# Layer-0 windowed attention pipeline: when gate tiles are loaded, when the softmax normaliser is transposed, and how deep the output tile is buffered

A Trainium2 kernel in Tile, reviewed for correctness before it was run.

## The reference

~~~python
import jax, jax.numpy as jnp
from jax import lax
import numpy as np
D_MODEL = 1024
BATCH = 1
SEQ = 2048
DEPTH = 2
GRID_W = 64
CTX_LEN = 256
N_MIXERS = 2
BLK = 128
WINDOW = 128
ROPE_BASE = 10000.0
EPS = 1e-6
NEG_INF = -1e30
A_HEADS = 16
A_KV_HEADS = 4
A_GROUP = A_HEADS // A_KV_HEADS
A_HEAD_DIM = 64
A_WIDTH = A_HEADS * A_HEAD_DIM
A_KV_WIDTH = A_KV_HEADS * A_HEAD_DIM
A_IN = A_WIDTH + 2 * A_KV_WIDTH + A_WIDTH
B_HEADS = 16
B_NOPE = 64
B_ROPE = 32
B_V = 64
B_Q_RANK = 256
B_KV_RANK = 128
B_WIDTH = B_HEADS * B_V
B_IN = B_Q_RANK + B_KV_RANK + B_ROPE + B_WIDTH
kernel_name = "hybrid_swa_sink_mla_dit_prefix"
def rmsnorm(x, g):
    xf = x.astype(jnp.float32)
    y = xf * lax.rsqrt(jnp.mean(xf * xf, axis=-1, keepdims=True) + EPS)
    return (y * g.astype(jnp.float32)).astype(x.dtype)
def axial_rope_tables(n_tokens, rot_dim, dtype):
    n_rows = n_tokens // GRID_W
    row = jnp.broadcast_to(jnp.arange(n_rows)[:, None], (n_rows, GRID_W)).reshape(-1)
    col = jnp.broadcast_to(jnp.arange(GRID_W)[None, :], (n_rows, GRID_W)).reshape(-1)
    nf = rot_dim // 4
    inv = ROPE_BASE ** (-jnp.arange(nf, dtype=jnp.float32) / nf)
    ar = row.astype(jnp.float32)[:, None] * inv
    ac = col.astype(jnp.float32)[:, None] * inv
    ang = jnp.concatenate([ar, ar, ac, ac], axis=-1)
    return jnp.cos(ang).astype(dtype), jnp.sin(ang).astype(dtype)
def apply_rope(x, cos, sin):
    a1, a2, b1, b2 = jnp.split(x, 4, axis=-1)
    rot = jnp.concatenate([-a2, a1, -b2, b1], axis=-1)
    shp = (x.shape[1],) + (1,) * (x.ndim - 3) + (x.shape[-1],)
    return x * cos.reshape(shp) + rot * sin.reshape(shp)
def modulate(x, g, shift, scale):
    return rmsnorm(x, g) * (1 + scale) + shift
def mixer_a(h, hc, w_in, sinks, w_o, cos, sin, ctx_out):
    bsz, S, _ = h.shape
    dt = h.dtype
    q, k, v, g = jnp.split(h @ w_in, [A_WIDTH, A_WIDTH + A_KV_WIDTH, A_WIDTH + 2 * A_KV_WIDTH], axis=-1)
    q = apply_rope(q.reshape(bsz, S, A_KV_HEADS, A_GROUP, A_HEAD_DIM), cos, sin)
    k = apply_rope(k.reshape(bsz, S, A_KV_HEADS, A_HEAD_DIM), cos, sin)
    v = v.reshape(bsz, S, A_KV_HEADS, A_HEAD_DIM)
    kvc = hc @ w_in[:, A_WIDTH:A_WIDTH + 2 * A_KV_WIDTH]
    kc, vc = jnp.split(kvc.reshape(bsz, -1, 2 * A_KV_HEADS, A_HEAD_DIM), 2, axis=2)
    sink_logit = sinks.astype(jnp.float32).reshape(A_KV_HEADS, A_GROUP)
    scale = A_HEAD_DIM ** -0.5
    kp = jnp.pad(k, ((0, 0), (BLK, BLK), (0, 0), (0, 0)))
    vp = jnp.pad(v, ((0, 0), (BLK, BLK), (0, 0), (0, 0)))
    def block(i):
        qs = lax.dynamic_slice_in_dim(q, i * BLK, BLK, axis=1)
        ks = lax.dynamic_slice_in_dim(kp, i * BLK, 3 * BLK, axis=1)
        vs = lax.dynamic_slice_in_dim(vp, i * BLK, 3 * BLK, axis=1)
        q_pos = i * BLK + jnp.arange(BLK)
        k_pos = (i - 1) * BLK + jnp.arange(3 * BLK)
        valid = (jnp.abs(q_pos[:, None] - k_pos[None, :]) <= WINDOW) & (k_pos >= 0)[None, :] & (k_pos < S)[None, :]
        s_loc = jnp.einsum('bqhgd,bkhd->bhgqk', qs, ks).astype(jnp.float32) * scale
        s_loc = jnp.where(valid, s_loc, NEG_INF)
        s_ctx = jnp.einsum('bqhgd,bkhd->bhgqk', qs, kc).astype(jnp.float32) * scale
        sink = jnp.broadcast_to(sink_logit[None, :, :, None, None], s_loc.shape[:-1] + (1,))
        p = jax.nn.softmax(jnp.concatenate([s_loc, s_ctx, sink], axis=-1), axis=-1).astype(dt)
        n_loc = 3 * BLK
        return (jnp.einsum('bhgqk,bkhd->bqhgd', p[..., :n_loc], vs)
                + jnp.einsum('bhgqk,bkhd->bqhgd', p[..., n_loc:-1], vc))
    o = lax.map(block, jnp.arange(S // BLK))
    o = jnp.moveaxis(o, 0, 1).reshape(bsz, S, A_WIDTH)
    y = (o * jax.nn.silu(g)) @ w_o
    if not ctx_out:
        return y, None
    C = hc.shape[1]
    qc = (hc @ w_in[:, :A_WIDTH]).reshape(bsz, C, A_KV_HEADS, A_GROUP, A_HEAD_DIM)
    gc = hc @ w_in[:, A_WIDTH + 2 * A_KV_WIDTH:]
    s = jnp.einsum('bqhgd,bkhd->bhgqk', qc, kc).astype(jnp.float32) * scale
    sink = jnp.broadcast_to(sink_logit[None, :, :, None, None], s.shape[:-1] + (1,))
    p = jax.nn.softmax(jnp.concatenate([s, sink], axis=-1), axis=-1)[..., :-1].astype(dt)
    oc = jnp.einsum('bhgqk,bkhd->bqhgd', p, vc).reshape(bsz, C, A_WIDTH)
    yc = (oc * jax.nn.silu(gc)) @ w_o
    return y, yc
def mixer_b(h, hc, w_in, q_norm_g, w_uq, kv_norm_g, w_ukv, w_o, cos, sin, ctx_out):
    bsz, S, _ = h.shape
    C = hc.shape[1]
    dt = h.dtype
    splits = [B_Q_RANK, B_Q_RANK + B_KV_RANK, B_Q_RANK + B_KV_RANK + B_ROPE]
    cq, ckv, kr, g = jnp.split(h @ w_in, splits, axis=-1)
    q = (rmsnorm(cq, q_norm_g) @ w_uq).reshape(bsz, S, B_HEADS, B_NOPE + B_ROPE)
    qn, qr = q[..., :B_NOPE], apply_rope(q[..., B_NOPE:], cos, sin)
    kv = (rmsnorm(ckv, kv_norm_g) @ w_ukv).reshape(bsz, S, B_HEADS, B_NOPE + B_V)
    kn, v = kv[..., :B_NOPE], kv[..., B_NOPE:]
    kr = apply_rope(kr, cos, sin)
    ckv_c, kr_c = jnp.split(hc @ w_in[:, B_Q_RANK:splits[2]], [B_KV_RANK], axis=-1)
    kv_c = (rmsnorm(ckv_c, kv_norm_g) @ w_ukv).reshape(bsz, C, B_HEADS, B_NOPE + B_V)
    kn_c, v_c = kv_c[..., :B_NOPE], kv_c[..., B_NOPE:]
    kn_all = jnp.concatenate([kn_c, kn], axis=1)
    kr_all = jnp.concatenate([kr_c, kr], axis=1)
    v_all = jnp.concatenate([v_c, v], axis=1)
    scale = (B_NOPE + B_ROPE) ** -0.5
    def block(i):
        qn_b = lax.dynamic_slice_in_dim(qn, i * BLK, BLK, axis=1)
        qr_b = lax.dynamic_slice_in_dim(qr, i * BLK, BLK, axis=1)
        s = (jnp.einsum('bqhd,bkhd->bhqk', qn_b, kn_all)
             + jnp.einsum('bqhr,bkr->bhqk', qr_b, kr_all)).astype(jnp.float32) * scale
        p = jax.nn.softmax(s, axis=-1).astype(dt)
        return jnp.einsum('bhqk,bkhd->bqhd', p, v_all)
    o = lax.map(block, jnp.arange(S // BLK))
    o = jnp.moveaxis(o, 0, 1).reshape(bsz, S, B_WIDTH)
    y = (o * jax.nn.silu(g)) @ w_o
    if not ctx_out:
        return y, None
    qc = (rmsnorm(hc @ w_in[:, :B_Q_RANK], q_norm_g) @ w_uq).reshape(bsz, C, B_HEADS, B_NOPE + B_ROPE)
    gc = hc @ w_in[:, splits[2]:]
    s = (jnp.einsum('bqhd,bkhd->bhqk', qc[..., :B_NOPE], kn_c)
         + jnp.einsum('bqhr,bkr->bhqk', qc[..., B_NOPE:], kr_c)).astype(jnp.float32) * scale
    p = jax.nn.softmax(s, axis=-1).astype(dt)
    oc = jnp.einsum('bhqk,bkhd->bqhd', p, v_c).reshape(bsz, C, B_WIDTH)
    yc = (oc * jax.nn.silu(gc)) @ w_o
    return y, yc
def setup_inputs(seed: int = 0) -> dict:
    key = jax.random.key(seed)
    ks = jax.random.split(key, 24)
    f = jnp.float32
    D = D_MODEL
    def w(k, shape, fan_in):
        return jax.random.normal(k, shape, f) * fan_in ** -0.5
    def gain(k, n):
        return 1.0 + 0.02 * jax.random.normal(k, (n,), f)
    return {
        "x": jax.random.normal(ks[0], (BATCH, SEQ, D), f),
        "c": jax.random.normal(ks[1], (BATCH, D), f),
        "ctx": jax.random.normal(ks[2], (BATCH, CTX_LEN, D), f),
        "c_ctx": jax.random.normal(ks[3], (D,), f),
        "norm_g_0": gain(ks[4], D),
        "ada_w_0": w(ks[5], (D, 3 * D), D),
        "ada_b_0": 0.02 * jax.random.normal(ks[6], (3 * D,), f),
        "a_w_in_0": w(ks[7], (D, A_IN), D),
        "a_sinks_0": 0.5 * jax.random.normal(ks[8], (A_HEADS,), f),
        "a_w_o_0": w(ks[9], (A_WIDTH, D), A_WIDTH),
        "norm_g_1": gain(ks[10], D),
        "ada_w_1": w(ks[11], (D, 3 * D), D),
        "ada_b_1": 0.02 * jax.random.normal(ks[12], (3 * D,), f),
        "b_w_in_1": w(ks[13], (D, B_IN), D),
        "b_q_norm_1": gain(ks[14], B_Q_RANK),
        "b_w_uq_1": w(ks[15], (B_Q_RANK, B_HEADS * (B_NOPE + B_ROPE)), B_Q_RANK),
        "b_kv_norm_1": gain(ks[16], B_KV_RANK),
        "b_w_ukv_1": w(ks[17], (B_KV_RANK, B_HEADS * (B_NOPE + B_V)), B_KV_RANK),
        "b_w_o_1": w(ks[18], (B_WIDTH, D), B_WIDTH),
        "final_g": gain(ks[19], D),
    }
def reference(x, c, ctx, c_ctx, norm_g_0, ada_w_0, ada_b_0, a_w_in_0, a_sinks_0, a_w_o_0,
              norm_g_1, ada_w_1, ada_b_1, b_w_in_1, b_q_norm_1, b_w_uq_1, b_kv_norm_1,
              b_w_ukv_1, b_w_o_1, final_g):
    S = x.shape[1]
    cos_a, sin_a = axial_rope_tables(S, A_HEAD_DIM, x.dtype)
    cos_b, sin_b = axial_rope_tables(S, B_ROPE, x.dtype)
    layers = [
        (norm_g_0, ada_w_0, ada_b_0, (a_w_in_0, a_sinks_0, a_w_o_0)),
        (norm_g_1, ada_w_1, ada_b_1, (b_w_in_1, b_q_norm_1, b_w_uq_1, b_kv_norm_1, b_w_ukv_1, b_w_o_1)),
    ]
    for i in range(DEPTH):
        g_norm, ada_w, ada_b, mp = layers[i]
        last = i == DEPTH - 1
        shift, scale, gate = jnp.split(jax.nn.silu(c) @ ada_w + ada_b, 3, axis=-1)
        shift_c, scale_c, gate_c = jnp.split(jax.nn.silu(c_ctx) @ ada_w + ada_b, 3, axis=-1)
        h = modulate(x, g_norm, shift[:, None], scale[:, None])
        hc = modulate(ctx, g_norm, shift_c, scale_c)
        if i % N_MIXERS == 0:
            y, yc = mixer_a(h, hc, *mp, cos_a, sin_a, not last)
        else:
            y, yc = mixer_b(h, hc, *mp, cos_b, sin_b, not last)
        x = x + gate[:, None] * y
        if not last:
            ctx = ctx + gate_c * yc
    return rmsnorm(x, final_g)
_drawn_inputs = setup_inputs
def setup_inputs(seed=0):
    import zlib
    import numpy as np
    out = dict(_drawn_inputs(seed))
    spreads = {}
    factors = {'norm_g_0': 8.0,
     'ada_b_0': 3.583,
     'a_sinks_0': 8.0,
     'norm_g_1': 8.0,
     'ada_b_1': 4.819,
     'b_q_norm_1': 8.0,
     'b_kv_norm_1': 8.0,
     'final_g': 2.824}
    for name, (base, spread) in spreads.items():
        noise = np.random.default_rng([zlib.crc32(name.encode()), seed]).standard_normal(out[name].shape)
        drawn = base * np.exp(spread * noise) if base else spread * noise
        out[name] = __import__('jax').numpy.asarray(drawn.astype(out[name].dtype))
    for name, factor in factors.items():
        out[name] = (out[name] * factor).astype(out[name].dtype)
    return out
~~~

## The kernel before

This version deadlocked:

~~~text
DeadlockException: Deadlock detected!
Tile gt_6366 (needed by I-6367, InstDMACopy from kernel.py::35) is waiting for a slot of tag 'gt' (without tag= or offset=, a tile's tag is its name) of pool 'a2v' (bufs=4); all of that tag's slots are held by gt_6150, gt_6186, gt_6235, gt_6298.
Tile pT_6292 (needed by I-6293, InstMatmult from kernel.py::506) is waiting for a slot of tag 'pT' (without tag= or offset=, a tile's tag is its name) of pool 'a2pt' (bufs=2); all of that tag's slots are held by pT_6264, pT_6270.
If the tiles on a line above must be live at the same time, raise bufs= for their tag or give some of them another tag.
  line 1351, in kernel: with _tile.TileContext(nc, schedule_with_timeline_sim=True) as tc:
~~~

Parts that the change does not touch are left out, as marked.

~~~python
from contextlib import ExitStack
import concourse.bass as bass
import concourse.tile as tile
from concourse import mybir
from concourse.masks import make_identity
from concourse._compat import with_exitstack
F32 = mybir.dt.float32
F32R = mybir.dt.float32r
F16 = mybir.dt.float16
BF16 = mybir.dt.bfloat16
AF = mybir.ActivationFunctionType
ALU = mybir.AluOpType
AX = mybir.AxisListType
PSUM = bass.MemoryType.PSUM
DRAM = bass.MemoryType.DRAM
D = 1024
KT = 8
S = 2048
C = 256
T = S + C
NT = T // 128
NC_ = C // 128
EPS = 1e-6
PS = 15.0 * 0.6931471805599453
ET = mybir.EngineType
ORDERED = {ET.PE, ET.Activation, ET.DVE, ET.Pool}
@with_exitstack
def body(ctx: ExitStack, tc: tile.TileContext, x, c, ctxt, c_ctx, norm_g_0, ada_w_0, ada_b_0,
# ... lines 29 to 31 left out
    V, A, G, PE = nc.vector, nc.scalar, nc.gpsimd, nc.tensor
# ... lines 33 to 35 left out
    def mk(name, bufs=1, side="left", space=None):
        return tc.alloc_tile_pool(name=name, bufs=bufs, side=side, reuse_waits="tile",
# ... lines 38 to 41 left out
    const = ctx.enter_context(tc.tile_pool(name="const", bufs=1))
    dram = ctx.enter_context(tc.tile_pool(name="dram", bufs=1, space=DRAM))
    def dtile(name, shape, dt=F32):
        return dram.tile(shape, dt, name=name, tag=name)
    ident = const.tile([128, 128], F32, name="ident", tag="ident")
    make_identity(nc, ident)
    mhalf = const.tile([128, 1], F32, name="mhalf", tag="mhalf")
    V.memset(mhalf, -0.5)
    vsc = const.tile([128, 1], F32, name="vsc", tag="vsc")
    vinv = const.tile([128, 1], F32, name="vinv", tag="vinv")
# ... lines 52 to 63 left out
    def rstd(pool, ss, n, name):
        ms = pool.tile([128, 1], F32, name=name + "m", tag=name + "m")
        V.tensor_scalar(out=ms, in0=ss, scalar1=1.0 / n, scalar2=EPS, op0=ALU.mult, op1=ALU.add)
        r0 = pool.tile([128, 1], F32, name=name + "r", tag=name + "r")
        G.tensor_tensor(out=r0, in0=ms, in1=mhalf, op=ALU.pow)
        t = pool.tile([128, 1], F32, name=name + "t", tag=name + "t")
# ... lines 70 to 77 left out
    silT = const.tile([128, 16], F32, name="silT", tag="silT")
    ada_d = [dtile(f"adad{i}", [2, 3, D]) for i in range(2)]
    cols_1 = const.tile([128, 2, 2, KT], F32, name="cols1", tag="cols1")
    cols_0 = const.tile([128, 2, KT, 2], F32, name="cols0", tag="cols0")
# ... lines 82 to 94 left out
    def bank():
        return pst_1.tile([128, 4, 128], F32, name="pt", tag="pt")
    def cond(pool):
        cs = pool.tile([16, 128], F32, name="cs", tag="cs", bufs=1)
# ... lines 99 to 105 left out
        both, upper = [pool.tile([128, KT, 4], F32R, name=nm, tag=nm) for nm in ("silB", "silU")]
# ... lines 107 to 112 left out
    def rows_0(pool):
        b = pool.tile([4, 4, 512], F32, name="brow", tag="brow")
        g = pool.tile([4, 2, 512], F32, name="grow", tag="grow")
        one = pool.tile([4, 1], F32, name="one", tag="one")
# ... lines 117 to 122 left out
    def ada0(n, w, sils, rows):
# ... lines 124 to 129 left out
        for k in range(KT):
            H = wp_1.tile([128, 512], F32R, name="wH", tag="wH")
            L = wp_1.tile([128, 512], F32R, name="wL", tag="wL")
# ... lines 133 to 149 left out
    ones = x_1.tile([128, 1], F32R, name="ones", tag="ones", bufs=1)
    V.tensor_scalar(out=ones, in0=ident[:, 0:1], scalar1=0.0, scalar2=1.0, op0=ALU.mult, op1=ALU.add)
    def ada1(layer, n):
# ... lines 153 to 156 left out
        acc = [x_1.tile([128, 512], F32, name=f"adacc{s}", tag=f"adacc{s}", bufs=1) for s in conds]
        for k in range(KT):
            w = x_1.tile([128, 512], F32, name="adw", tag="wraw", bufs=6)
# ... lines 160 to 166 left out
        rows = x_1.tile([1, 2, 512], F32, name="adrow", tag="adrow", bufs=1)
# ... lines 168 to 170 left out
        for s in conds:
            p = bank().rearrange("p a b -> p (a b)")
            H = x_1.tile([128, 512], F32R, name="adaccH", tag="adaccH", bufs=1)
            L = x_1.tile([128, 512], F32R, name="adaccL", tag="wraw", bufs=6)
# ... lines 175 to 183 left out
    vmx = work_1.tile([128, 2, NT], F32, name="vmx", tag="vmx", bufs=1)
    def value_scale():
        m = small_1.tile([128, 2], F32, name="vm", tag="vm", bufs=1)
# ... lines 187 to 192 left out
        r = small_1.tile([1, 128], F32, name="vr", tag="vr", bufs=1)
# ... lines 194 to 201 left out
    def modulated(g):
        xs = []
        def load(j):
            xt = work_1.tile([128, D], F32, name="xt", tag="xt", bufs=3)
            dma(out=xt, in_=tok_src(3 * g + j))
            xs.append(xt)
            if j == 2:
                tabs[g] = work_1.tile([128, 2, 384], F32, name="csa", tag="csa", bufs=3)
                dma(out=tabs[g], in_=rot_a[:, :, g * 384:(g + 1) * 384])
        def norm(j):
            ss = small_1.tile([128, 1], F32, name="ss", tag="ss")
            xr = work_1.tile([128, D], F32, name="xr", tag="xr", bufs=3)
# ... lines 214 to 217 left out
        def turned(k):
            if k == 0:
                hts[g] = [hp_1.tile([128, KT, 384], F32R, name=nm, tag=nm) for nm in ("hH", "hL")]
# ... lines 221 to 225 left out
            tmp = work_1.tile([128, 384], F32, name="tmp", tag="tmp")
# ... lines 227 to 233 left out
    COLS = (1024, 0, 512, 1536, 2048)
    ws = {}
    def weights(wi, ks, first=False):
        res = ws.setdefault(wi, {})
        for k in ks:
            raw = x_1.tile([128, 512], F32, name="wraw", tag="wraw", bufs=6)
            dma(out=raw, in_=a_w_in[k * 128:(k + 1) * 128, COLS[wi]:COLS[wi] + 512])
            H = wp_1.tile([128, 512], F32R, name="wH", tag="wH")
            L = wp_1.tile([128, 512], F32R, name="wL", tag="wL")
# ... lines 243 to 263 left out
    def block(wi, g, c0):
# ... lines 265 to 267 left out
        p = psm_1.tile([128, 512], F32, name="pm", tag="pm")
# ... lines 269 to 273 left out
    def heads(wi, g, u):
        ps_ = []
        def fin():
            cs_, sn = [tabs[g][:, i, :] for i in range(2)]
            t = [work_1.tile([128, 2, 384], F32, name=f"rt{i}", tag=f"rt{i}") for i in range(2)]
# ... lines 279 to 283 left out
            H = work_1.tile([128, 2, 384], F32R, name="qH", tag="qH")
            L = work_1.tile([128, 2, 384], F32R, name="qL", tag="qL")
# ... lines 286 to 301 left out
    def values(g, j):
# ... lines 303 to 306 left out
        p = psm_1.tile([128, 512], F32, name="pm", tag="pm")[:, 0:256]
# ... lines 308 to 311 left out
        vv = work_1.tile([128, 256], F32, name="vv", tag="vv")
# ... lines 313 to 316 left out
    def gate_part(wi, g, cb):
        p = block(wi, g, cb * 128)
        gs = x_1.tile([128, 384], F32, name="gs", tag="gs")
# ... lines 320 to 330 left out
    zero = pool.tile([128, 2 * KT], F32, name="zero", tag="zero")
# ... lines 332 to 334 left out
    for i in range(4):
        a = hp_1.tile([128, KT, 384], F32R, name="adaw", tag=("hH", "hL")[i % 2]).bitcast(F32)
# ... lines 337 to 349 left out
    ADA = ({1: [(0, 4), (0, 5)], 2: [(1, 2), (1, 3)], 3: [(1, 0)]}, {1: [(1, 1)], 2: [(1, 4)], 3: [(1, 5)]})
    for hf in range(2):
        g0 = 3 * hf
        for wi in range(5 - hf):
# ... lines 354 to 367 left out
            if hf == 1 and wi == 2:
                rows_1 = small_1.tile([32, 128], F32, name="arows", tag="arows", bufs=1)
# ... lines 370 to 374 left out
    close(pst_1, small_1, work_1)
    late2_2 = mk("a2v", 2)
    w0p_2 = mk("a2c")
    small_2 = mk("a2s", 3)
    pss_2 = mk("a2ps", 2, space=PSUM)
    kc = w0p_2.tile([128, 4, 2, 256], F32R, name="kc", tag="kc")
    for kv in range(4):
        dma(out=kc[:, kv], in_=kk_d[kv, :, :, 0:C])
    kws = [w0p_2.tile([128, 2, 384], F32R, name=f"kw{kv}", tag=f"kw{kv}") for kv in range(4)]
    sink = w0p_2.tile([128, 16], F32, name="sink", tag="sink")
    dma(out=sink, in_=a_sinks.partition_broadcast(128))
    sink8 = w0p_2.tile([128, 16], F32, name="sink8", tag="sink8")
    V.tensor_scalar(out=sink8, in0=sink, scalar1=8.0, scalar2=None, op0=ALU.mult)
    msk = w0p_2.tile([128, 3, 640], F32, name="msk", tag="msk")
# ... lines 389 to 392 left out
    def load_v(t):
        raws[t] = late2_2.tile([128, 4, 64], F32, name="vraw", tag="vraw", bufs=3)
        dma(out=raws[t].rearrange("p h d -> p (h d)"), in_=vv_d[t])
        if t < NC_:
            vals[t] = late2_2.tile([128, 4, 128], F16, name=f"vc{t}", tag=f"vc{t}", bufs=1)
        else:
            vals[t] = late2_2.tile([128, 4, 128], F16, name="vt", tag="vt", bufs=6)
    def split_v(t):
        raw, dst = raws.pop(t), vals[t]
        A.activation(out=dst[:, :, 0:64], in_=raw, func=AF.Copy, scale=vsc)
        V.scalar_tensor_tensor(out=dst[:, :, 64:128], in0=raw, scalar=vsc, in1=dst[:, :, 0:64],
                               op0=ALU.mult, op1=ALU.subtract)
    def unit(t, kv):
        wt = [j for j in range(t - 1, t + 2) if t >= NC_ and NC_ <= j < NT]
        if t < NT - 1:
            wt.sort(key=lambda j: (j + 1) % 3)
        return dict(kv=kv, t=t, wt=wt, nw=len(wt) * 128, nk=len(wt) * 128 + 256)
    units = [unit(t, kv) for t in range(NT) for kv in range(4)]
    ogs, rest = {}, []
    def load_unit(u):
        kv, t, wt = u["kv"], u["t"], u["wt"]
        hs = slice(kv * 4, kv * 4 + 4)
        new = [] if not wt else wt if t in (NC_, NT - 1) else [t + 1]
        u["kw"] = kws[kv]
        for i, j in enumerate(new):
            o = (i if t == NT - 1 else (j + 1) % 3) * 128
            dma(out=kws[kv][:, :, o:o + 128], in_=kk_d[kv, :, :, j * 128:(j + 1) * 128])
        u["q2"] = w0p_2.tile([128, 4, 128], F32R, name="q2", tag="q2", bufs=3)
        dma(out=u["q2"], in_=q2_d[t // 3][hs, :, (t % 3) * 128:(t % 3 + 1) * 128].rearrange("h p t -> p h t"), eng=A)
        for j in wt if kv == 0 else []:
            if j not in vals:
                load_v(j)
    def load_gate(u):
        kv, t = u["kv"], u["t"]
        u["gt"] = late2_2.tile([128, 2, 128], F32, name="gt", tag="gt", bufs=4)
        dma(out=u["gt"], in_=ga_d[t // 3][:, 2 * kv:2 * kv + 2, (t % 3) * 128:(t % 3 + 1) * 128])
    def sinks(u):
        hs = slice(u["kv"] * 4, u["kv"] * 4 + 4)
        u["s"] = work_2.tile([128, 4, 641], F32, name="s4", tag="s4")
        u["mx"] = small_2.tile([128, 4, 2], F32, name="mx", tag="mx")
        for o in (u["s"][:, :, u["nk"]:u["nk"] + 1], u["mx"][:, :, 1:2]):
            G.tensor_copy(out=o, in_=sink8[:, hs].unsqueeze(2))
    def score(u, g):
        nw, nk, kv, wt, q2 = u["nw"], u["nk"], u["kv"], u["wt"], u["q2"]
        p = pss_2.tile([128, 1024], F32, name="pS", tag="pS")
        PE.matmul(p[:, C:512], q2[:, g, :], kc[:, kv, 0, :], start=True, stop=False)
        PE.matmul(p[:, C:512], q2[:, g, :], kc[:, kv, 1, :], start=False, stop=True)
        r = 0
        if nw:
            kw = u["kw"]
            PE.matmul(p[:, 512:512 + nw], q2[:, g, :], kw[:, 0, 0:nw], start=True, stop=False)
            PE.matmul(p[:, 512:512 + nw], q2[:, g, :], kw[:, 1, 0:nw], start=False, stop=True)
            r = wt[0] - u["t"] + 1
            assert all((wt[i] - u["t"] + 1) % 3 == (r + i) % 3 for i in range(len(wt)))
        V.tensor_tensor_reduce(out=u["s"][:, g, 0:nk], in0=p[:, C:C + nk], in1=msk[:, r, 0:nk], op0=ALU.add, op1=ALU.max,
                               scale=1.0, scalar=-3e38, accum_out=u["mx"][:, g, 0:1])
    def maxima(u):
        u["nm"] = nm = small_2.tile([128, 4], F32, name="nm", tag="nm")
        V.tensor_reduce(out=nm, in_=u["mx"], axis=AX.X, op=ALU.max)
        V.tensor_scalar(out=nm, in0=nm, scalar1=-0.125, scalar2=PS, op0=ALU.mult, op1=ALU.add)
    def expo(u):
        u["sm"] = small_2.tile([128, 4], F32, name="sm", tag="sm", bufs=4)
        for g in range(4):
            s = u["s"][:, g, 0:u["nk"] + 1]
            A.activation(out=s, in_=s, func=AF.Exp, bias=u["nm"][:, g:g + 1], scale=0.125, accum_out=u["sm"][:, g:g + 1])
    def halves(u):
        nw, s = u["nw"], u["s"]
        if not nw:
            return
        i = units.index(u) % 2 * 3072
        hl = hls[:, i:i + 8 * nw]
        hd = mid_2.tile([128, 8 * 3, 128], F16, name="hd", tag="hd", bufs=3)[:, 0:8 * nw // 128]
        u["hd"] = hd.rearrange("p (w g k) q -> p w g k q", w=2, g=4)
        h4 = hl.rearrange("p (w g k) -> p w g k", w=2, g=4)
        n = nw // 32
        A.copy(out=h4[:, 0], in_=s[:, :, C:C + nw])
        nc.sync.dma_start_transpose(out=hd[:, 0:n], in_=hl[:, 0:4 * nw])
        G.tensor_tensor(out=h4[:, 1], in0=s[:, :, C:C + nw], in1=h4[:, 0], op=ALU.subtract)
        nc.sync.dma_start_transpose(out=hd[:, n:2 * n], in_=hl[:, 4 * nw:8 * nw])
    def turn(u):
        u["hp"] = mid_2.tile([128, 2, 4, 2, 128], F16, name="hp", tag="hp")
        u["pt"] = []
        for r in range(2):
            p = pst_2.tile([128, 2, 2, 128], F32, name="pT", tag="pT")
            for g in range(2):
                for k in range(2):
                    PE.transpose(out=p[:, g, k], in_=u["s"][:, 2 * r + g, k * 128:(k + 1) * 128], identity=ident)
            u["pt"].append(p)
            A.copy(out=u["hp"][:, 0, 2 * r:2 * r + 2], in_=p)
    def turned(u):
        for r in range(2):
            ph, pl = [u["hp"][:, w, 2 * r:2 * r + 2] for w in range(2)]
            V.tensor_tensor(out=pl, in0=u["pt"][r], in1=ph, op=ALU.subtract)
    def value(u, i):
        wt, kv = u["wt"], u["kv"]
        n = len(wt) + 2
        if i >= n:
            return
        if i == 0:
            u["acc"] = psv_2.tile([128, 512], F32, name="pV", tag="pV")
        vs = vals[([0, 1] + wt)[i]][:, kv, :]
        for w in range(2):
            PE.matmul(u["acc"], vs, u["hp"][:, w, :, i, :] if i < 2 else u["hd"][:, w, :, i - 2, :],
                      start=(i == 0 and w == 0), stop=(i == n - 1 and w == 1))
    def norms(u):
        V.reciprocal(out=u["sm"], in_=u["sm"])
        rb = late2_2.tile([128, 4, 64], F32, name="rb", tag="rb", bufs=1)
        A.copy(out=rb, in_=u["sm"].unsqueeze(2).broadcast_to([128, 4, 64]))
        u["rb"] = rb
    def norms_2(u):
        rb, gt = u["rb"], u["gt"]
        pr_ = pst_2.tile([128, 2, 2, 128], F32, name="pT", tag="pT")
        for j in range(2):
            PE.transpose(out=pr_[:, 0, j, :], in_=rb[:, 2 * j:2 * j + 2, :].rearrange("p g d -> p (g d)"), identity=ident)
        V.scalar_tensor_tensor(out=gt, in0=pr_[:, 0], scalar=vinv, in1=gt, op0=ALU.mult, op1=ALU.mult)
    def lower(u):
        u["tl"] = late2_2.tile([64, 2, 2, 128], F32, name="tl", tag="tl", bufs=1)
        A.copy(out=u["tl"], in_=u["acc"][64:128, :].rearrange("p (j w q) -> p j w q", w=2, q=128))
    def join(u):
        ah = u["acc"][0:64, :].rearrange("p (j w q) -> p j w q", w=2, q=128)
        u["o"] = late2_2.tile([128, 2, 128], F32, name="u", tag="u", bufs=2)
        for w in range(2):
            V.tensor_tensor(out=u["o"][64 * w:64 * w + 64], in0=ah[:, :, w, :], in1=u["tl"][:, :, w, :], op=ALU.add)
    def gated(u):
        G.tensor_tensor(out=u["o"], in0=u["o"], in1=u["gt"], op=ALU.mult)
    def split_o(u, w):
        kv, t = u["kv"], u["t"]
        if kv == 0 and w == 0:
            ogs[t] = [late_2.tile([128, 8, 128], F32R, name=nm, tag=nm) for nm in ("ogH", "ogL")]
        ogH, ogL = [a[:, kv * 2:kv * 2 + 2, :] for a in ogs[t]]
        if w == 0:
            A.copy(out=ogH, in_=u["o"])
            return
        G.tensor_tensor(out=ogL, in0=u["o"], in1=ogH.bitcast(F32), op=ALU.subtract)
        if kv == 3:
            project(t)
    gates = {}
    def project(t):
        hold = {}
        ogH, ogL = ogs.pop(t)
        def part(nh, k):
            ns = slice(nh * 512, (nh + 1) * 512)
            if k == 0:
                hold["p"] = psy_2.tile([128, 512], F32, name="py", tag="py")
                if nh == 0:
                    if t in (0, NC_):
                        gates[0] = w1_2.tile([128, D], F32, name="gate", tag="gate")
                        dma(out=gates[0], in_=ada_d[0][1 if t == 0 else 0, 2].partition_broadcast(128))
                    hold["x"] = late_2.tile([128, D], F32, name="xt", tag="xt")
                    dma(out=hold["x"], in_=tok_src(t))
            p, xt = hold["p"], hold["x"]
            PE.matmul(p, ogH[:, k, :], woH[:, k, ns], start=(k == 0), stop=False)
            PE.matmul(p, ogH[:, k, :], woL[:, k, ns], start=False, stop=False)
            PE.matmul(p, ogL[:, k, :], woH[:, k, ns], start=False, stop=(k == KT - 1))
            if k < KT - 1:
                return
            y = late_2.tile([128, 512], F32, name="y", tag="y", bufs=1)
            V.tensor_tensor(out=y, in0=p, in1=gates[0][:, ns], op=ALU.mult)
            G.tensor_tensor(out=xt[:, ns], in0=y, in1=xt[:, ns], op=ALU.add)
            if nh == 1:
                stores.append(lambda: dma(out=x1_d[t], in_=xt))
        rest.extend(lambda nh=nh, k=k: part(nh, k) for nh in range(2) for k in range(KT))
    stores, wos_ = [], {}
    def wo_load(k):
        wos_[k] = late_2.tile([128, D], F32, name="woraw", tag="xt")
        dma(out=wos_[k], in_=a_w_o[k * 128:(k + 1) * 128, :])
    def wo_split(k):
        raw = wos_.pop(k)
        A.copy(out=woH[:, k], in_=raw)
        G.tensor_tensor(out=woL[:, k], in0=raw, in1=woH[:, k].bitcast(F32), op=ALU.subtract)
    nu = len(units)
    def at_0(n):
        return units[n] if 0 <= n < nu else None
    def stage(n):
        us, ue, ut, uv = [at_0(n - d) for d in range(4)]
        ua, ug, up = [at_0(n - d) for d in (4, 5, 6)]
        def parts(m):
            for _ in range(m if n > 8 else 0):
                if rest:
                    rest.pop(0)()
        todo_, stores[:] = stores[:], []
        if n + 1 < nu:
            load_unit(units[n + 1])
        if ue:
            load_gate(ue)
        for f in todo_:
            f()
        if n < KT:
            wo_load(n)
        if 0 < n <= KT:
            wo_split(n - 1)
        for j in [j for j, r in ready.items() if r <= n]:
            ready.pop(j)
            split_v(j)
        for j in raws:
            ready.setdefault(j, n + 2)
        if us:
            sinks(us)
        if ug:
            gated(ug)
        if up:
            split_o(up, 1)
        if ua:
            lower(ua)
        if ue:
            expo(ue)
        if uv:
            turned(uv)
            norms(uv)
        if us:
            score(us, 0)
        if ua:
            join(ua)
        parts(1)
        if us:
            score(us, 1)
        if ue:
            halves(ue)
        if ut:
            turn(ut)
        parts(1)
        if uv:
            value(uv, 0)
        if us:
            score(us, 2)
        if uv:
            value(uv, 1)
        parts(1)
        if ug:
            split_o(ug, 0)
        if us:
            score(us, 3)
            maxima(us)
        if uv:
            value(uv, 2)
            norms_2(uv)
        parts(1 if len(rest) < 24 else 2)
        if uv:
            value(uv, 3)
            value(uv, 4)
    ready = {}
    load_unit(units[0])
    load_v(0)
    load_v(1)
    for j in list(raws):
        split_v(j)
    run([f for g in range(3, 6) for f in project_in(4, g)])
    close(psm_1, hp_1, x_1, wp_1)
    work_2 = mk("a2k", 3)
    mid_2 = mk("a2m", 2)
    pre_2 = mk("a2p", 1, "right")
    w1_2 = mk("a2w", 1, "right")
    late_2 = mk("a2l", 2, "right")
    pst_2 = mk("a2pt", 2, space=PSUM)
    psv_2 = mk("a2pv", 1, space=PSUM)
    psy_2 = mk("a2py", 1, "right", PSUM)
    woH = w1_2.tile([128, KT, D], F32R, name="woH", tag="woH")
    woL = w1_2.tile([128, KT, D], F32R, name="woL", tag="woL")
    raw_3 = pre_2.tile([128, 4096], F32, name="wraw", tag="pre")
    hls = raw_3.bitcast(F16)
    with tc.manual_schedule(engines=ORDERED | {ET.SP}):
        for n in range(nu + 7):
            if n == nu + 2:
                wb_raw = raw_3[:, 0:KT * 416].rearrange("p (k n) -> p k n", n=416)
                for i in range(2):
                    dma(out=wb_raw[:, 4 * i:4 * i + 4],
                        in_=b_w_in[i * 512:(i + 1) * 512, 0:416].rearrange("(k p) n -> p k n", p=128))
            stage(n)
    for f in stores:
        f()
    close(mid_2, work_2, small_2, w0p_2, late2_2, psv_2, pst_2, pss_2)
    ckp = mk("ckp")
    ckH = ckp.tile([128, T], F32R, name="ckH", tag="ckH")
    ckL = ckp.tile([128, T], F32R, name="ckL", tag="ckL")
    late_3 = mk("b1l")
    small_3 = mk("b1s", 2)
    work_3 = mk("b1k")
    w2_3 = mk("b1w2")
    wp_3 = mk("b1c")
    hp_3 = mk("b1h", 2)
    x2_3 = mk("b1x", 2)
    pst_3 = mk("b1pt", 3, space=PSUM)
    psm_3 = mk("b1pm", 3, space=PSUM)
    wH = w2_3.tile([128, KT, 416], F32R, name="wbH", tag="wbH")
    wL = w2_3.tile([128, KT, 416], F32R, name="wbL", tag="wbL")
    def split_in(raw, h, l, eng):
        A.copy(out=h, in_=raw)
        eng.tensor_tensor(out=l, in0=raw, in1=h.bitcast(F32), op=ALU.subtract)
    def gate_w(k):
        raw = raw_3[:, (k % 4) * 1024:(k % 4 + 1) * 1024]
        dma(out=raw, in_=b_w_in[k * 128:(k + 1) * 128, 416:1440])
        split_in(raw, wgH[:, k], wgL[:, k], G if k % 4 < 2 else V)
    def rope_k(dst, src, lt):
        t1 = wk_3.tile([128, 32], F32, name="krt1", tag="krt1")
        t2 = wk_3.tile([128, 32], F32, name="krt2", tag="krt2")
        v = lambda a: a.rearrange("p (r w e) -> p r w e", w=2, e=8)
        V.tensor_tensor(out=t1, in0=src, in1=csb[:, lt, :], op=ALU.mult)
        for w in range(2):
            V.tensor_tensor(out=v(t2)[:, :, w, :], in0=v(src)[:, :, 1 - w, :], in1=v(snb[:, lt, :])[:, :, w, :], op=ALU.mult)
        G.tensor_tensor(out=dst, in0=v(t1), in1=v(t2), op=ALU.add)
    grp = {}
    def fetch(t):
        xt = (x2_3 if t in (2, 3) else work_3).tile([128, D], F32, name="xt", tag="xt", bufs=2)
        dma(out=xt, in_=x1_d[t])
        grp["x", t] = xt
    def front(gi):
        st = {}
        def norm(j):
            t = 2 * gi + j
            ss = small_3.tile([128, 1], F32, name="ss", tag="ss")
            xt = st["x", j] = grp.pop(("x", t))
            junk = work_3.tile([128, D], BF16, name="junk", tag="junk")
            A.activation(out=junk, in_=xt, func=AF.Square, accum_out=ss)
            r = rstd(small_3, ss, D, "rs")
            A.activation(out=xt, in_=xt, func=AF.Copy, scale=r)
        def turned(u):
            if u == 0:
                if gi < NT // 2 - 1:
                    hb = hp_3.tile([128, 2, KT, 256], F32R, name="hb", tag="hb")
                else:
                    hb = pre_2.tile([128, 2, KT, 256], F32R, name="hb8", tag="pre")
                grp[gi] = [hb[:, 0], hb[:, 1]]
            hH, hL = grp[gi]
            p = pst_3.tile([128, 4, 128], F32, name="pt", tag="pt")
            for i in range(4):
                k = 2 * u + i // 2
                PE.transpose(out=p[:, i, :], in_=st["x", i % 2][:, k * 128:(k + 1) * 128], identity=ident)
            p = p.rearrange("p (k j) c -> p k (j c)", k=2)
            tmp = work_3.tile([128, 2, 256], F32, name="tmp", tag="tmp")
            s = 1 if gi == 0 else 0
            for i in range(2):
                k = 2 * u + i
                ca, cb = [cols_1[:, s, q, k:k + 1] for q in (1, 0)]
                A.activation(out=hH[:, k, :], in_=p[:, i], func=AF.Identity, bias=cb, scale=ca)
                V.tensor_scalar(out=tmp[:, i], in0=p[:, i], scalar1=ca, scalar2=cb, op0=ALU.mult, op1=ALU.add)
            us = slice(2 * u, 2 * u + 2)
            V.tensor_tensor(out=hL[:, us, :], in0=tmp, in1=hH[:, us, :].bitcast(F32), op=ALU.subtract)
            if u == 3 and 0 < gi < NT // 2 - 1:
                for j in range(2):
                    fetch(2 * gi + 2 + j)
        def proj(j, u):
            t = 2 * gi + j
            c0 = 0 if t >= NC_ else 256
            js = slice(j * 128, (j + 1) * 128)
            hH, hL = grp[gi]
            if u == 0:
                st["p", j] = psm_3.tile([128, 512], F32, name="pm", tag="pm")
            p = st["p", j]
            for k in range(2 * u, 2 * u + 2):
                PE.matmul(p[:, c0:416], hH[:, k, js], wH[:, k, c0:416], start=(k == 0), stop=False)
                PE.matmul(p[:, c0:416], hH[:, k, js], wL[:, k, c0:416], start=False, stop=False)
# ... lines 744 to 746 left out
            cn = st["cn", j] = late_3.tile([128, 416], F32, name="cn", tag="cn")
            for lo, hi in ((0, 256), (256, 384)):
                if lo < c0:
                    continue
                sq = late_3.tile([128, 256], F32, name="sq", tag="qs", bufs=2)
                ssq = small_3.tile([128, 1], F32, name=f"ssq{lo}", tag=f"ssq{lo}")
# ... lines 753 to 761 left out
        def latents(j):
# ... lines 763 to 765 left out
            pc = pst_3.tile([128, 4, 128], F32, name="pt", tag="pt")
# ... lines 767 to 771 left out
            if t >= NC_:
                if j == 0:
                    st["cq"] = [wk_3.tile([128, 2, 256], F32R, name=n, tag=n) for n in ("cqH", "cqL")]
# ... lines 775 to 779 left out
            krs = late_3.tile([32, 2, 128], F32R, name="krs", tag="krs")
# ... lines 781 to 792 left out
        def q_nope(b):
            if b % 2 == 0:
                st["qn"] = wk_3.tile([128, 2, 256], F32, name="qn", tag="qn", bufs=2)
            p = psm_3.tile([128, 512], F32, name="pm", tag="pm")[:, 0:256]
# ... lines 797 to 801 left out
        def q_rope(r):
            if r == 0:
                st["tab"] = wk_3.tile([128, 2, 256], F32, name="rtab", tag="rtab")
                dma(out=st["tab"], in_=rot_b[:, :, (gi - 1) * 256:gi * 256])
            p = psm_3.tile([128, 512], F32, name="pm", tag="pm").rearrange("p (w q) -> p w q", w=2)
            for w in range(2):
                query(p[:, w], 1024 + 256 * r + 128 * w)
            t = [wk_3.tile([128, 2, 256], F32, name=f"qrt{i}", tag=f"qrt{i}") for i in range(2)]
# ... lines 810 to 823 left out
    def gates_of(gi):
        hH, hL = grp[gi]
        st = {}
        def part(cb, u):
            cs_ = slice(cb * 128, (cb + 1) * 128)
            if u == 0:
                st["p"] = psg_3.tile([128, 512], F32, name="pg", tag="pg")
# ... lines 831 to 835 left out
            if u == 1:
                gs = wk_3.tile([128, 256], F32, name="gs", tag="gs", bufs=2)
# ... lines 838 to 841 left out
    inv = const.tile([128, 16], F32, name="inv", tag="inv")
    def bounds():
        g2 = small_3.tile([128, 1], F32, name="g2", tag="g2", bufs=1)
        dma(out=g2, in_=b_kv_norm.rearrange("(p o) -> p o", o=1))
        V.tensor_tensor(out=g2, in0=g2, in1=g2, op=ALU.mult)
        wv = work_3.tile([128, 16, 64], F32, name="wv", tag="xt", bufs=2)
# ... lines 848 to 850 left out
        p = psm_3.tile([128, 512], F32, name="pm", tag="pm")
        for j in range(8):
            PE.matmul(p[:, j:j + 1], wv[:, j * 128:(j + 1) * 128], g2, start=True, stop=True)
        sc = small_3.tile([128, 8], F32, name="sc", tag="sc", bufs=1)
# ... lines 855 to 858 left out
        r = small_3.tile([128, 8], F32, name="sr", tag="sr", bufs=1)
# ... lines 860 to 870 left out
    csb = wp_3.tile([128, 16, 32], F32, name="csb", tag="csb")
    snb = wp_3.tile([128, 16, 32], F32, name="snb", tag="snb")
    dma(out=csb, in_=cos_b.rearrange("(t p) d -> p t d", p=128))
    dma(out=snb, in_=sin_b.rearrange("(t p) d -> p t d", p=128))
    gqk = wp_3.tile([128, 384], F32, name="gqk", tag="gqk")
# ... lines 876 to 887 left out
    uH = u_3.tile([128, 2, 1536], F32R, name="uH", tag="uH")
    uL = u_3.tile([128, 2, 1536], F32R, name="uL", tag="uL")
    psg_3 = mk("b1pg", 2, "right", PSUM)
    wgH = wg_3.tile([128, KT, 1024], F32R, name="wgH", tag="wgH")
    wgL = wg_3.tile([128, KT, 1024], F32R, name="wgL", tag="wgL")
# ... lines 893 to 906 left out
    SC = 96.0 ** -0.5
    KCH = [(i * 512, min(512, T - i * 512)) for i in range(5)]
    NP = 6
    NP0 = NP * 128
    LAG = 4
# ... lines 912 to 917 left out
    def key_tiles(pool, i):
        kT[i] = [pool.tile([96, T], F32R, name=f"kT{i}{j}", tag=f"kT{i}{j}") for j in range(2)]
# ... lines 920 to 922 left out
    def wu_steps(j):
        st = {}
        def load():
            st["raw"] = wu_4.tile([128, 4, 2, 64], F32, name="wuraw", tag="wuraw", bufs=1)
            dma(out=st["raw"].rearrange("p h w d -> p (h w d)"), in_=b_w_ukv[:, j * 512:(j + 1) * 512])
            st["sb"] = wu_4.tile([128, 4, 64], F32, name="sb", tag="sb", bufs=1)
# ... lines 929 to 931 left out
        def part(w):
            if w == 0:
                st["H"] = wu_4.tile([128, 2, 4, 64], F32R, name="wuH", tag="wuH")
                st["L"] = wu_4.tile([128, 2, 4, 64], F32R, name="wuL", tag="wuL")
# ... lines 936 to 939 left out
    stash = k0p.tile([128, T], F32R, name="ks", tag="ks")
# ... lines 941 to 957 left out
    def gen_v(j, t, p):
# ... lines 959 to 963 left out
        vt = (vpB if j % 2 else vpA).tile([128, 4, 128], F16, name="vt", tag="vt")
# ... lines 965 to 968 left out
    def rbank():
        return psr_4.tile([128, 512], F32, name="pR", tag="pR")
    def first_gens():
        def one(i, f):
            p = pss_4.tile([128, 512], F32, name="pS", tag="pS") if i % 3 else rbank()
# ... lines 974 to 978 left out
    def load_q(h, ch):
        qf = qs_[h, ch] = q_4.tile([96, 2, 256], F32, name="qf", tag="qf", bufs=1)
        for w in range(2):
            dma(out=qf[:, w, :], in_=qb_d[2 * ch + w][:, h, :], eng=A)
    def split_q(h, ch, w):
        if w == 0:
            qf = qs_[h, ch].rearrange("p w q -> p (w q)")
            qH, qL = [q_4.tile([96, 512], F32R, name=n, tag=n) for n in ("qH", "qL")]
# ... lines 987 to 991 left out
    def score(u, i):
# ... lines 993 to 996 left out
        if i == 0:
            u["s"] = sp_4.tile([128, T], F32, name="s", tag="s")
            u["mx"] = small_4.tile([128, 4], F32, name="mx", tag="mx")
# ... lines 1000 to 1002 left out
        if i == 0:
            u["p"] = pss_4.tile([128, 1024], F32, name="pA", tag="pA", bufs=1)
        p = u["p"][:, i * 512:i * 512 + 512] if i < 2 else pss_4.tile([128, 512], F32, name="pS", tag="pS")[:, 0:kn]
# ... lines 1006 to 1014 left out
    def maximum(u):
        m = u["m"] = small_4.tile([128, 1], F32, name="m", tag="m")
# ... lines 1017 to 1019 left out
    def expo(u):
        s, b = u["s"], u["b"]
        if b % 4 == 0:
            sums[u["h"], b // 4] = small_4.tile([128, 4], F32, name="sm", tag="sm")
        sm = sums[u["h"], b // 4]
        A.activation(out=s, in_=s, func=AF.Exp, bias=u["m"], scale=SC, accum_out=sm[:, b % 4:b % 4 + 1])
    def halves(u):
        s = u["s"]
        u["pT"] = work_4.tile([128, 2, NT, 128], F16, name="pT", tag="pT", bufs=4)
        hl = work_4.tile([128, 2, T - NP0], F16, name="hl", tag="hl", bufs=2)
# ... lines 1030 to 1033 left out
    def turn(u):
        u["pt"] = []
        for r in range(2):
            p = pst_4.tile([128, 3, 128], F32, name="pt", tag="pt")
# ... lines 1038 to 1049 left out
    def load_gate(h, ch):
        gt = gts[h, ch] = work_4.tile([128, 256], F32, name="gt", tag="gt", bufs=4)
# ... lines 1052 to 1054 left out
    def value(u, t):
        h, b = u["h"], u["b"]
        if t == 0:
            u["acc"] = psv_4.tile([128, 2, 128], F32, name="pV", tag="pV")
# ... lines 1059 to 1061 left out
    def gather(u):
        h, b = u["h"], u["b"]
        if b % 4 == 0:
            outs[h, b // 4] = dict(x=work_4.tile([128, 4, 128], F32, name="ox", tag="ox", bufs=2),
                                   l=work_4.tile([128, 2, 128], F32, name="ol", tag="ol", bufs=1),
                                   o=work_4.tile([128, 2, 128], F32, name="ou", tag="ou", bufs=2))
# ... lines 1068 to 1080 left out
    def join(u):
# ... lines 1082 to 1087 left out
        if w:
            rb = g["rb"] = work_4.tile([128, 2, 2, 64], F32, name="rb", tag="rb", bufs=1)
# ... lines 1090 to 1129 left out
    def wo_load(q):
        wraw[q] = x_5.tile([128, 512], F32, name="woraw", tag="woraw")
# ... lines 1132 to 1147 left out
    def out_steps(lt, pool, extra):
        st = {}
        eng = None if extra else A
        def load_og():
            st["og"] = pool.tile([128, 8, 128], F32, name="og", tag="og")
            dma(out=st["og"], in_=ob_d[lt // 4][:, :, (lt % 4) * 128:(lt % 4 + 1) * 128], eng=eng)
            for w in "HL":
                st[w] = pool.tile([128, 8, 128], F32R, name="og" + w, tag="og" + w)
            A.copy(out=st["H"], in_=st["og"])
            (G if extra else V).tensor_tensor(out=st["L"], in0=st["og"], in1=st["H"].bitcast(F32), op=ALU.subtract)
        def load_x():
            st["x"] = box["in"].tile([128, D], F32, name="xt", tag="xt", bufs=2)
            dma(out=st["x"], in_=x1_d[NC_ + lt], eng=eng)
        cuts = (0, 512, 1024) if lt < S // 128 - 1 else (0, 512, 768, 1024)
        def part(q, k):
            ns = slice(cuts[q], cuts[q + 1])
            n = cuts[q + 1] - cuts[q]
            if k == 0:
                st["p"] = psy_5.tile([128, 512], F32, name="py", tag="py")
# ... lines 1167 to 1173 left out
            y = box["in"].tile([128, 512], F32, name="y", tag="y", bufs=1 + extra)[:, 0:n]
            V.tensor_tensor(out=y, in0=p, in1=box["gate"][:, ns], op=ALU.mult)
            V.tensor_tensor(out=x[:, ns], in0=x[:, ns], in1=y, op=ALU.add)
            if q == 0:
                st["ss"] = box["in"].tile([128, 4], F32, name="ss", tag="ss", bufs=2)
# ... lines 1179 to 1193 left out
    def step(n):
        us, ue, ut, uv = at(n), at(n - 1), at(n - 2), at(n - LAG)
        ug, uj, ud = at(n - LAG - 1), at(n - LAG - 2), at(n - LAG - 3)
        def values(lo, hi):
            for t in range(lo, hi) if uv else ():
                value(uv, t)
        h, b, nxt = -1, -1, None
        if us:
# ... lines 1202 to 1205 left out
            if b % 4 == 1:
                load_gate(h, b // 4)
            if h and h % 2 == 0 and 3 <= b < 13:
                move_k(b - 3)
# ... lines 1210 to 1226 left out
        if left:
            left[0]()
        if ue:
            expo(ue)
        if at(n - 3):
            turned(at(n - 3), 1)
# ... lines 1233 to 1242 left out
        values(0, 4)
        if ue:
            halves(ue)
        if left[2:]:
            left[2]()
# ... lines 1248 to 1250 left out
        for _ in range(min(4, len(tail))):
            tail.pop(0)()
        if ut:
            turn(ut)
            turned(ut, 0)
        if ug:
            shift(ug)
# ... lines 1258 to 1277 left out
    with tc.manual_schedule(engines=ORDERED | {ET.SP}):
        for n in range(nu):
            if n == 15 * 16:
# ... lines 1281 to 1283 left out
                woH_5 = w1_5.tile([128, KT, D], F32R, name="woHb", tag="woHb")
                woL_5 = w1_5.tile([128, KT, D], F32R, name="woLb", tag="woLb")
# ... lines 1286 to 1292 left out
    for nm, src in (("gate", ada_d[1][0, 2]), ("fg", final_g)):
        box[nm] = in_5.tile([128, D], F32, name=nm, tag=nm)
# ... lines 1295 to 1307 left out
_INS = ['x', 'c', 'ctx', 'c_ctx', 'norm_g_0', 'ada_w_0', 'ada_b_0', 'a_w_in_0', 'a_sinks_0', 'a_w_o_0',
        'norm_g_1', 'ada_w_1', 'ada_b_1', 'b_w_in_1', 'b_q_norm_1', 'b_w_uq_1', 'b_kv_norm_1',
        'b_w_ukv_1', 'b_w_o_1', 'final_g']
def _constants():
# ... lines 1312 to 1323 left out
    for i, f in enumerate((np.cos, np.sin)):
        rot[:, i, C:] = np.tile(f(rows["a"]).astype(np.float32).T, (4, 1))
    res["rot_a"] = rot
    res["rot_b"] = np.stack([np.tile(f(rows["b"]).astype(np.float32).T, (8, 1)) for f in (np.cos, np.sin)], axis=1)
# ... lines 1328 to 1335 left out
def kernel(**inputs):
# ... lines 1337 to 1347 left out
    for name, a in arrays.items():
        args.append(nc.dram_tensor(name, a.shape, _mybir.dt.from_np(a.dtype), kind="ExternalInput").ap())
    args.append(nc.dram_tensor("out_0_dram", (1, S, D), F32, kind="ExternalOutput").ap())
# ... lines 1351 to 1355 left out
~~~

## The change

The attention loop is a hand-ordered software pipeline in which each unit passes through seven stages. The change moves `norms_2`, which transposes the broadcast reciprocal sums and folds them into the gate tile, one stage later, so that it borrows a `pT` PSUM slot between `turned` and the next `turn`. The gate load also moves one stage later, so four `gt` slots cover a gate's life. A third buffer for the `u` output tile lets `join` write without waiting for the split of an older unit.

~~~diff
--- before.py
+++ after.py
@@ -509,9 +509,9 @@
         u["tl"] = late2_2.tile([64, 2, 2, 128], F32, name="tl", tag="tl", bufs=1)
         A.copy(out=u["tl"], in_=u["acc"][64:128, :].rearrange("p (j w q) -> p j w q", w=2, q=128))
     def join(u):
         ah = u["acc"][0:64, :].rearrange("p (j w q) -> p j w q", w=2, q=128)
-        u["o"] = late2_2.tile([128, 2, 128], F32, name="u", tag="u", bufs=2)
+        u["o"] = late2_2.tile([128, 2, 128], F32, name="u", tag="u", bufs=3)
         for w in range(2):
             V.tensor_tensor(out=u["o"][64 * w:64 * w + 64], in0=ah[:, :, w, :], in1=u["tl"][:, :, w, :], op=ALU.add)
     def gated(u):
         G.tensor_tensor(out=u["o"], in0=u["o"], in1=u["gt"], op=ALU.mult)
@@ -572,10 +572,10 @@
                     rest.pop(0)()
         todo_, stores[:] = stores[:], []
         if n + 1 < nu:
             load_unit(units[n + 1])
-        if ue:
-            load_gate(ue)
+        if ut:
+            load_gate(ut)
         for f in todo_:
             f()
         if n < KT:
             wo_load(n)
@@ -601,8 +601,9 @@
             norms(uv)
         if us:
             score(us, 0)
         if ua:
+            norms_2(ua)
             join(ua)
         parts(1)
         if us:
             score(us, 1)
@@ -624,9 +625,8 @@
             score(us, 3)
             maxima(us)
         if uv:
             value(uv, 2)
-            norms_2(uv)
         parts(1 if len(rest) < 24 else 2)
         if uv:
             value(uv, 3)
             value(uv, 4)
~~~

## The check

The check is the build for the chip, then a run in the instruction-level simulator with its race detector on. The run must end, and the outputs must be finite and agree with the reference within bounds. The ways it can end:

A. it passes
B. a data race: two accesses to the same memory (SBUF, PSUM or DRAM) that nothing orders, a PSUM bank conflict among them
C. a semaphore race: a wait that different increments can meet, or an increment or clear that is not ordered with a wait and can change what the wait sees
D. deadlock or hang: instructions wait on each other for ever, whether the build finds the cycle, the simulator stops, or the run times out
E. NaN or inf turns up in an output or on the way
F. wrong values: finite, but they differ from the reference by more than the check allows
G. a read of memory that was never written or still holds another tile's data, or an access out of bounds
H. the build refuses the kernel: no space, an operand or instruction that the hardware rules do not allow, or a check of the builder such as low-precision accumulation
I. the chip stops the program with an error

## The review, before the run

Notation: in `stage(n)`, us..uv are units n..n-3, ua is n-4, ug n-5 and up n-6. PE, Activation, DVE, Pool and SP each run in program order.

**The reported cycle (`pT`, bufs=2).** Before, `turn(ut)` took both slots, and `norms_2(uv)` wanted a third in the same stage. Only the next stage's `turned` would free one, and that sat behind `norms_2`'s own DVE multiply.
- Now `turned(uv)` frees both slots of unit n-3, `norms_2(ua)` takes one, and `turn(ut)` takes the other for r=0.
- For r=1, `turn` waits on the DVE `scalar_tensor_tensor` of `norms_2`. That instruction needs PE work issued earlier, DVE work ahead of it and the gate that SP requested two stages earlier. The cycle is gone.

**`gt` (bufs=4).** Unit m loads at stage m+2, is scaled at m+4 and read by `gated` at m+5. At stage n the live tiles are n-5, n-4, n-3 and the new n-2, which makes four. The new tile takes the slot of n-6, whose `gated` ran in stage n-1. `norms_2` reads a gate that SP requested two stages earlier.

**`rb` (bufs=1), the least trusted place.** `norms(uv)` now writes `rb` of unit n-3 earlier in the code than `norms_2(ua)` reads `rb` of n-4. ACT therefore stalls at `A.copy(out=rb, ...)` until the PE transposes of n-4 finish. The question is whether those transposes need any later ACT work.
- On PE, `score(us, 0)` comes first. It needs `q2` (DMA from stage n-1) and a `pS` slot freed by DVE's reduce of `score(n-1, 2)`.
- The transposes need `rb` of n-4 (ACT, stage n-1) and a `pT` slot. That slot is freed by `turned(uv)`, which needs `hp` copies that ACT made in stage n-1.
- DVE's `score(us, 0)` and `sinks` on Pool each need the `s4` slot of n-3, last read by `turn` in stage n-1.

None of these waits on ACT at or after the stalled copy, so it is a stall and not a cycle. Each unit keeps its own `u["rb"]`, so the data are right.

**`u` (bufs=3).** It is written in `join` at m+4 and last read by `split_o(up, 1)` at m+6. Three are live, and the slot of n-7 is already free.

**`tl` and `pV` (bufs=1).** `lower` and `join` of n-4 precede `value(uv, 0)`, and `lower` precedes the stalled `rb` copy on ACT.

**Other depths.** `sm` lives three stages with 4 buffers, `hd` three with 3, `hp` two with 2 and `s4` three with 3. `ogH` has 2, and four parts a stage finish sixteen in time.

**Edges.** At stage 4, unit 0 has its gate (stage 2) and `rb` (stage 3). Unit 71 loads its gate at stage 73, runs `norms_2` at 75, `gated` at 76 and its last split at 77. The loop reaches 78.

**PSUM.** `pS` uses 4 banks, `pT` 2, `pV` 1 and `py` 1. That is the eight banks the Trainium skill's PSUM page gives, unchanged.

**Layout.** The transposed `rb` has partitions (w d) and columns j, as `gt` and `u["o"]` do. Only the written half `pr_[:, 0]` is read. The in-place multiply takes one PSUM tensor input.

**Space.** The third `u` costs 1 KiB per partition. Approximate pool bytes are:
- a2v 21504, a2c 34432, a2s 320
- a2k 30816, a2m 26624
- a2p 16384, a2w 69632, a2l 26624
- visible const about 1000

The sum is near 227,300, against the 229,376 active bytes the SBUF page gives. It fits only with a small DMA scratch. The old layout had already got as far as scheduling this loop at about 226,300, so the scratch must be well below the usual 16 KiB. Constants in omitted lines and the overlap with phase-1 pools cannot be checked, so this is the main residual risk.

**Numerics.** The same factors are applied, only at a different time.

Chances: A 74, B 2, C 1, D 9, E 1, F 3, G 1, H 8, I 1.

Forecast: A

## The result

The version produced NaN or inf.

~~~text
NonfiniteError: x1d17_117 has 131072 nan elements, 100%
~~~

## The repair

A later version passed the same check. Against the failing version:

~~~diff
--- before.py
+++ after.py
@@ -652,18 +652,20 @@
     hls = raw_3.bitcast(F16)
     with tc.manual_schedule(engines=ORDERED | {ET.SP}):
         for n in range(nu + 7):
             if n == nu + 2:
                 wb_raw = raw_3[:, 0:KT * 416].rearrange("p (k n) -> p k n", n=416)
                 for i in range(2):
                     dma(out=wb_raw[:, 4 * i:4 * i + 4],
                         in_=b_w_in[i * 512:(i + 1) * 512, 0:416].rearrange("(k p) n -> p k n", p=128))
             stage(n)
+        while rest:
+            rest.pop(0)()
     for f in stores:
         f()
     close(mid_2, work_2, small_2, w0p_2, late2_2, psv_2, pst_2, pss_2)
     ckp = mk("ckp")
     ckH = ckp.tile([128, T], F32R, name="ckH", tag="ckH")
     ckL = ckp.tile([128, T], F32R, name="ckL", tag="ckL")
     late_3 = mk("b1l")
     small_3 = mk("b1s", 2)
     work_3 = mk("b1k")
~~~

## Why

The last token tile of layer 0 is never stored, because the loop ends with half of its output projection still queued.

**How the store is reached.** `split_o(u, 1)` calls `project(t)` when `kv == 3`. `project` does no projection work at once. It puts 16 closures on `rest`, eight `k` values for each of two halves `nh`. Only the very last one, `nh == 1` with `k == KT - 1`, reaches `stores.append(lambda: dma(out=x1_d[t], in_=xt))`. In the printed lines closures run only when `parts` pops them.

**The count.** There are 18 × 4 = 72 units, so `for n in range(nu + 7)` runs stages 0 to 78.
- `up` is unit n-6, so tile t (its `kv == 3` unit is 4t+3) is queued at stage 4t+9. Tile 0 comes at stage 9, the first stage in which `parts` pops anything (`n > 8`).
- A stage pops four: `parts(1)` three times and then `parts(1 if len(rest) < 24 else 2)`. `rest` never exceeds 16, so the last is also one.
- Tile t therefore needs stages 4t+9 to 4t+12. The queue is empty just before the next tile arrives, so there is no backlog and no slack.
- Tile 17 is queued at stage 77 and needs stages 77 to 80. The loop has only 77 and 78. Eight closures run, all of `nh == 0`. The eight of `nh == 1` stay in `rest`.

After the loop, `for f in stores: f()` issues what is in `stores`, and nothing for tile 17 had been put there by then. Tile 16 finished in stage 76 and its store went out in stage 77.

**The message.** One tile is 128 × 1024 = 131072 elements, which is exactly `x1d17_117 has 131072 nan elements, 100%`. The store covers the whole `xt`, so skipping it leaves every element unwritten, and the simulator fills unwritten memory with NaN. Layer 1 reads the tile through `fetch` (`dma(out=xt, in_=x1_d[t])`) and `load_x`. The message does not say at which instruction the check was made.

**The repair.** `while rest: rest.pop(0)()` runs the eight remaining closures after the last stage. They do the second half's matmuls, gating and residual add, and append the store. The existing `for f in stores` loop then issues it. This cures the fault: the store is appended before that loop and `x1_d[17]` is written. The drain is the repair's only change, and the later version passed.

**What has nothing to do with it.** The change itself (the later `load_gate` and `norms_2`, and `bufs=3` for `u`) does not move `split_o(up, 1)`, the pop rate or the loop bound. The earlier version has the same shortfall in its code, but its build stopped at the deadlock, so that is not run. This version's failure in its data, and the later pass with these lines unchanged, show that the deadlock change did its job.

**Not settled.** Some lines are left out, `x1_d`'s definition and parts of layer 1 among them; in the printed lines `rest` is popped in `parts` alone. That it is the tensor named `x1d17` is inferred from the name and the size. Whether two more trips of the loop would also serve is not run.

## On a chip

It would do harm on a chip too: by the code, the store to `x1_d[17]` is never issued, so layer 1 would take whatever that DRAM held as the last 128 tokens. Layer 1 attends over all keys, so every output token would be affected, not only those 128. This rests on the code and the reference; whether the stale values would be finite on a chip is not shown.

## The review in hindsight

The step that went wrong is under "Other depths": "four parts a stage finish sixteen in time". It was offered to show that two `ogH` buffers suffice, and it holds only while the push's own stage and three more remain. The end of the loop was checked under "Edges", but only as far as "its last split at 77. The loop reaches 78." The last split was taken for the end of the work, although `split_o(up, 1)` is the place where `project(t)` starts it.

Joining the two statements gives the answer: 16 closures pushed at stage 77, four popped in each of stages 77 and 78, eight left. The lines that follow the loop were printed: `for f in stores: f()` and then `close(...)`, with nothing that empties `rest`. That `stores.append` sits in the sixteenth closure was visible as well.

The review confined its endgame to the tiles the change touched (`gt`, `rb`, `u`). The previous version stopped in the build, so none of its data had been checked, and the unchanged tail deserved the same count.

The analysis of the `pT` cycle, the `gt` depth and the `rb` stall was right: the build got through. The space risk it named as the main residual did not materialise.

## What to carry to other kernels

When a software pipeline defers work to a queue that is popped a fixed number of times per trip, take the last push, count the pops still to come (those after the push in its own trip and those of the trips left), and compare with the items then in the queue. Follow each result to its store, not just to the last pipeline stage, and look for a drain after the loop. After a deadlock fix, check the whole kernel afresh, because the earlier version never ran and may hide an older fault. An intermediate tensor that is 100% NaN at exactly one tile's size is a reason to look first for a store that is never issued.
